# A change to a kernel

A Trainium2 kernel in Tile. Each change is traced through the code before it is run; then its result is given, and at the end why.

## The inputs

From the reference program:

~~~python
D_MODEL = 1024
BATCH = 1
SEQ = 1024
DEPTH = 1
HYENA_WIDTH = D_MODEL // 2
ATTN_WIDTH = D_MODEL - HYENA_WIDTH
ATTN_HEAD_DIM = 64
ATTN_HEADS = ATTN_WIDTH // (2 * ATTN_HEAD_DIM)
IN_WIDTH = 3 * HYENA_WIDTH + 3 * ATTN_WIDTH
FILTER_EMB_DIM = 33
FILTER_ORDER = 64
FILTER_TARGET = 1e-2
FILTER_FAST_DECAY_PCT = 0.3
FILTER_SLOW_DECAY_PCT = 1.5
D_FF = 4 * D_MODEL
ROPE_THETA = 10000.0
Q_BLOCK = 128
NORM_EPS = 1e-6
SUBLN_EPS = 1e-5
kernel_name = 'hybrid_hyena_diffattn_encoder_block'
F32 = jnp.float32
_first_inputs = setup_inputs
_narrow_inputs = setup_inputs
~~~

The reference program's inputs, by name, type and shape:

~~~text
x: float32 [1, 1024, 1024]
attn_pre_gain: float32 [1, 1024]
attn_post_gain: float32 [1, 1024]
w_in: float32 [1, 1024, 3072]
conv_w: float32 [1, 3, 1536]
conv_b: float32 [1, 1536]
filt_w1: float32 [1, 33, 64]
filt_b1: float32 [1, 64]
filt_w2: float32 [1, 64, 64]
filt_b2: float32 [1, 64]
filt_w3: float32 [1, 64, 64]
filt_b3: float32 [1, 64]
filt_w4: float32 [1, 64, 1024]
filt_freq: float32 [1, 64]
filt_bias: float32 [1, 512]
lam_q1: float32 [1, 64]
lam_k1: float32 [1, 64]
lam_q2: float32 [1, 64]
lam_k2: float32 [1, 64]
subln_gain: float32 [1, 128]
w_out: float32 [1, 1024, 1024]
mlp_pre_gain: float32 [1, 1024]
mlp_post_gain: float32 [1, 1024]
w_up: float32 [1, 1024, 4096]
w_down: float32 [1, 4096, 1024]
~~~

## The kernel

This version passes the check below. Parts that the changes do not touch are left out, as marked.

~~~python
import math
import concourse.bass as bass
import concourse.tile as tile
from concourse import mybir
from concourse.masks import make_identity
from concourse._compat import with_exitstack
F32 = mybir.dt.float32
F32R = mybir.dt.float32r
I32 = mybir.dt.int32
AF = mybir.ActivationFunctionType
ALU = mybir.AluOpType
AX = mybir.AxisListType
PSUM = bass.MemoryType.PSUM
P = 128
D = 1024
L = 1024
KT = D // P
HW = 512
NH = 4
DH = 64
NF = 32
EPS = 1e-6
SUB_EPS = 1e-5
# ... lines 24 to 30 stand in the diff
EUV = "VPVPVPVV"
ELV = "PP"
EIV = "PPP"
EYC = "AP"
EWO = "PP"
EWL = "AV"
WL = 5
PSTEP = (11, 12, 15, 16, 19, 20, 23, 24)
VSTEP = (0, 1, 2, 3, 4, 5, 6, 7)
WSTEP = (25, 26, 27, 28, 29, 31, 32, 33)
NB = (1, 3)
LAGW = 2
SPL = (2, 1)
LDI = 3
STK = 3
TAIL = ((0, 0, (0, 1)), (1, 0, (2, 3)), (2, 0, (4, 5)), (3, 0, (6,)), (4, 1, (0, 1, 2, 3)), (5, 0, (7,)), (5, 1, (4, 5, 6, 7)))
LASTCUT = ((0, 512), (512, 256), (768, 256))
ET = mybir.EngineType
MAN = {ET.PE, ET.DVE, ET.Activation}
HALF = math.sqrt(0.5)
LAM_INIT = 0.8 - 0.6 * math.exp(0.0)
MAGIC = 12582912.0
PI_LO = 3.1415925
C1 = 6.28125
C2 = 0.0019350051879882812
C3 = 2.0 * math.pi - C1 - C2
@with_exitstack
def encoder_block(ctx, tc, a, out):
    nc = tc.nc
    mm = nc.tensor.matmul
    act = nc.scalar.activation
    V = nc.vector
    G = nc.gpsimd
    cp = ctx.enter_context(tc.tile_pool(name="cp", bufs=1))
    sm = ctx.enter_context(tc.tile_pool(name="sm", bufs=4))
    S = ctx.enter_context(tc.tile_pool(name="S", bufs=1))
    ps = ctx.enter_context(tc.tile_pool(name="ps", bufs=1, space=PSUM))
    turn = [0]
    NBUF = {"A": 32, "B": 12, "W": 6, "T": 8, "U": 6}
    def slot(tag, shape, dt, name):
        return S.tile(shape, dt, tag=tag, bufs=NBUF[tag], name=name)
    def bank(name, tag=None):
        if tag is None:
            tag = "ttox"[turn[0] % 4]
            turn[0] += 1
        return ps.tile([P, 512], F32, tag=tag, bufs=2 if tag == "t" else 1, name=name)
    def bank2(name):
        return ps.tile([P, 1024], F32, tag="b2", bufs=2, name=name)
    def f32(t):
        return t.bitcast(F32)
    def rsqrt(v, n, name):
        r = sm.tile([P, n], F32, tag=f"rs_r{n}", bufs=2, name=name + "_r")
        h = sm.tile([P, n], F32, tag=f"rs_h{n}", bufs=2, name=name + "_h")
        t = sm.tile([P, n], F32, tag=f"rs_t{n}", bufs=2, name=name + "_t")
        V.tensor_scalar(out=r.bitcast(I32), in0=v.bitcast(I32), scalar1=-0.5, scalar2=1597463007.0,
                        op0=ALU.mult, op1=ALU.add)
        V.tensor_scalar(out=h, in0=v, scalar1=-0.5, scalar2=None, op0=ALU.mult)
        yield
        for _ in range(3):
            V.tensor_tensor(out=t, in0=r, in1=r, op=ALU.mult)
            yield
            V.tensor_tensor(out=t, in0=t, in1=h, op=ALU.mult)
            yield
            V.scalar_tensor_tensor(out=r, in0=t, scalar=1.5, in1=r, op0=ALU.add, op1=ALU.mult)
            yield
        return r
    def mean_rstd(ssq, n, name):
        v = sm.tile([P, n], F32, tag="rs_v", name=name + "_v")
        r = sm.tile([P, n], F32, tag="rs_r", name=name + "_r")
        t = sm.tile([P, n], F32, tag="rs_t", name=name + "_t")
        act(out=t, in_=ssq, func=AF.Sqrt, scale=1.0 / D, bias=eps_t)
        V.tensor_scalar(out=v, in0=ssq, scalar1=-0.5 / D, scalar2=-0.5 * EPS, op0=ALU.mult, op1=ALU.add)
        V.reciprocal(out=r, in_=t)
        if n == 1:
            V.scalar_tensor_tensor(out=t, in0=r, scalar=v, in1=r, op0=ALU.mult, op1=ALU.mult)
        else:
            V.tensor_tensor(out=t, in0=r, in1=r, op=ALU.mult)
            V.tensor_tensor(out=t, in0=t, in1=v, op=ALU.mult)
        V.scalar_tensor_tensor(out=r, in0=t, scalar=1.5, in1=r, op0=ALU.add, op1=ALU.mult)
        return r
    def rounded(eng, out, in_):
        if eng == "A":
            act(out=out, in_=in_, func=AF.Copy)
        else:
            (G if eng == "P" else V).tensor_copy(out=out, in_=in_)
    def less(eng, out, in_, hi):
        (G if eng == "P" else V).tensor_tensor(out=out, in0=in_, in1=f32(hi), op=ALU.subtract)
# ... lines 118 to 121 left out
    ident = cp.tile([P, P], F32, name="ident")
    make_identity(nc, ident)
# ... lines 124 to 128 left out
    def load_x(i):
        xt = slot("T", [P, D], F32, f"x{i}")
        nc.sync.dma_start(out=xt, in_=xv[i])
        xs.append(xt)
# ... lines 133 to 138 left out
    def load_rows():
        nc.sync.dma_start(out=rows[8:44], in_=a["conv_w"].rearrange("o w (k p) -> (o w k) p", p=P))
        nc.sync.dma_start(out=rows[44:56], in_=a["conv_b"].rearrange("o (k p) -> (o k) p", p=P))
        nc.sync.dma_start(out=rows[56:57], in_=a["subln_gain"])
        for n, nm in enumerate(("filt_b1", "filt_b2", "filt_b3", "filt_freq")):
            nc.sync.dma_start(out=rows[57 + n:58 + n].rearrange("o (g f) -> o g f", g=2),
                              in_=a[nm].rearrange("(o g) f -> o g f", g=1).broadcast_to([1, 2, 64]))
    cols = cp.tile([P, 64], F32, name="cols")
    sub8 = cp.tile([P, 1], F32, name="sub8")
    gcols = cp.tile([P, 8], F32, name="gcols")
    def load_cols(t, to):
        n = t.shape[0]
        colp = bank("colp")
        nc.tensor.transpose(out=colp[:, 0:n], in_=t, identity=ident[0:n, 0:n])
        V.tensor_copy(out=to, in_=colp[:, 0:n])
    def pre_gain(k):
        return gcols[:, k:k + 1]
    def conv_w(w, c):
        return cols[:, 8 + w * 12 + c:9 + w * 12 + c]
    def conv_b(c):
        return cols[:, 44 + c:45 + c]
    def col_raw(w, c, name, tag="W"):
        raw = slot(tag, [P, KT, P], F32, name + "_raw")
        nc.sync.dma_start(out=raw, in_=w.rearrange("(k p) n -> p k n", p=P)[:, :, c * P:(c + 1) * P])
        return raw
    def col_split(raw, name, tag="W"):
        return col_split_as(raw, name, tag, [P, KT, P])
    def col_split_as(raw, name, tag, shape, eng="P"):
        hi = slot(tag, shape, F32R, name + "_hi")
        act(out=hi, in_=raw, func=AF.Copy)
        lo = slot(tag, shape, F32R, name + "_lo")
        less(eng, lo, raw, hi)
        return hi, lo
    def col_weights(w, c, name, tag="W"):
# ... lines 173 to 200 stand in the diff
            mm(out=pj[c][:, hf * 512:hf * 512 + 512], lhsT=w[:, k, :], rhs=hT[k][s][hf],
               start=(k == 0 and n == 0), stop=(k == KT - 1 and n == 2))
    def project(c):
        if c not in pj:
            for hf in range(2):
                for k in range(KT):
                    project_k(c, hf, k)
        return pj[c]
    hT = [[[None, None] for _ in range(2)] for _ in range(KT)]
    ssq = cp.tile([P, 8], F32, name="ssq")
    xn = {}
    def square(i):
        xn[i] = slot("U" if i < 4 else "B", [P, D], F32, f"xn{i}")
        act(out=xn[i], in_=xs[i], func=AF.Square, accum_out=ssq[:, i:i + 1])
    def normalize(i0, n):
        r = mean_rstd(ssq[:, i0:i0 + n], n, f"n1_{i0}")
        for i in range(n):
            V.tensor_scalar(out=xn[i0 + i], in0=xs[i0 + i], scalar1=r[:, i:i + 1], scalar2=None, op0=ALU.mult)
    def norm1_t(hf, k):
        tp = bank(f"n1t{hf}_{k}")
        for i in range(4):
            nc.tensor.transpose(out=tp[:, i * P:(i + 1) * P], in_=xn[4 * hf + i][:, k * P:(k + 1) * P], identity=ident)
        hi = slot("A", [P, 512], F32R, f"hT{k}_{hf}_0")
        lo = slot("A", [P, 512], F32R, f"hT{k}_{hf}_1")
        act(out=hi, in_=tp, func=AF.Identity, scale=pre_gain(k))
        V.scalar_tensor_tensor(out=lo, in0=tp, scalar=pre_gain(k), in1=f32(hi), op0=ALU.mult, op1=ALU.subtract)
        hT[k][0][hf], hT[k][1][hf] = hi, lo
    with tc.manual_schedule(engines=MAN | {ET.Pool}):
        raws = {4: col_raw(a["w_in"][0], 4, "wi4"), 8: col_raw(a["w_in"][0], 8, "wi8")}
        load_rows()
        for i in range(4, 8):
            load_x(i)
        for c in (5, 9):
            raws[c] = col_raw(a["w_in"][0], c, f"wi{c}", "B")
# ... lines 235 to 239 left out
        wcols[4] = col_split(raws[4], "wi4")
        for k in range(KT):
            norm1_t(0, k)
            if k == 1:
                wcols[8] = col_split(raws[8], "wi8")
            if k >= LAG:
                project_k(4, 0, k - LAG)
            if k >= LAG2:
                project_k(8, 0, k - LAG2)
            if 2 <= k < 6:
                square(2 + k)
            if k == 5:
                normalize(4, 2)
                load_cols(rows, cols)
                V.tensor_scalar(out=sub8, in0=cols[:, 56:57], scalar1=1.0 - LAM_INIT, scalar2=None, op0=ALU.mult)
        normalize(6, 2)
        for k in range(KT - LAG, KT):
            project_k(4, 0, k)
        for k in range(KT - LAG2, KT):
            project_k(8, 0, k)
        for k in range(KT):
            norm1_t(1, k)
            if k >= LAG:
                project_k(4, 1, k - LAG)
            if k == 3:
                wcols[5] = col_split(raws[5], "wi5", "B")
        for k in range(KT - LAG, KT):
            project_k(4, 1, k)
        wcols[9] = col_split(raws[9], "wi9", "B")
        raws[6] = col_raw(a["w_in"][0], 6, "wi6")
        for k in range(KT):
            project_k(8, 1, k)
        wcols[6] = col_split(raws[6], "wi6")
    def short_conv(c, tag, name):
        pt = project(c)
        o = slot(tag, [P, L], F32, name)
        act(out=o, in_=pt, func=AF.Identity, scale=conv_w(1, c), bias=conv_b(c))
        for (w, od, id_, n) in ((0, 128, 0, 896), (0, 1, 896, 127), (2, 0, 128, 896), (2, 896, 1, 127)):
            V.scalar_tensor_tensor(out=o[:, od:od + n], in0=pt[:, id_:id_ + n], scalar=conv_w(w, c),
                                   in1=o[:, od:od + n], op0=ALU.mult, op1=ALU.add)
        return o
    g_dram = [[tc.dram_tile([P, 2, 512], F32, name=f"gd{u}_{m}") for m in range(4)] for u in range(2)]
    q_dram = [[tc.dram_tile([P, 2, 512], F32, name=f"pq{u}_{m}") for m in range(2)] for u in range(4)]
    fwd = []
    def load_fwd():
        for j in range(4):
            t = slot("B", [P, 2, 2, 2, P], F32R, f"fw{j}")
            G.dma_start(out=t.rearrange("p a b c k -> p (a b c k)"), in_=a["c_fwd"][j])
            fwd.append(t)
    SLOT = [((0, 2, 1, 3)[j % 4], j // 4) for j in range(8)]
    def dft(pt, col, j, cs, rhs):
        for n, (s, o) in enumerate(((0, 0), (0, 1), (1, 0))):
            mm(out=pt[:, col:col + 256], lhsT=fwd[j // 2][:, j % 2, cs, s, :], rhs=rhs(j, o), start=(n == 0), stop=(n == 2))
    RE, IM = slice(0, 256), slice(256, 512)
    ADD, SUB, MUL = ALU.add, ALU.subtract, ALU.mult
    def tt(eng, out, x, y, op):
        (G if eng == "P" else V).tensor_tensor(out=out, in0=x, in1=y, op=op)
    def pairs(name):
        return slot("T", [P, 2, 512], F32, name)
    def copied(pt, name):
        t = slot("T", [P, 512], F32, name)
        nc.scalar.copy(out=t, in_=pt)
        return t
    def sum_diff(bank_of, j, name):
        hi = copied(bank_of(j + 4), f"c{name}{j}")
        lo = bank_of(j)
        t = pairs(f"sd{name}{j}")
        tt("V", t[:, 0, :], lo, hi, ADD)
        tt("V", t[:, 1, :], lo, hi, SUB)
        return t
    def eight(direct, crossed, nm, E):
        ev0 = sum_diff(direct, 0, "e" + nm)
        ev1 = pairs(f"ev1{nm}")
        p6 = copied(direct(6), f"p6{nm}")
        p2 = direct(2)
        tt("V", ev1[:, 0, :], p2, p6, ADD)
        if crossed is None:
            tt("V", ev1[:, 1, RE], p6[:, IM], p2[:, IM], SUB)
            tt("V", ev1[:, 1, IM], p2[:, RE], p6[:, RE], SUB)
        else:
            q6 = copied(crossed(6), f"q6{nm}")
            q2 = crossed(2)
            tt("V", ev1[:, 1, RE], q6[:, RE], q2[:, RE], SUB)
            tt("V", ev1[:, 1, IM], q2[:, IM], q6[:, IM], SUB)
        ex, ey = pairs(f"ex{nm}"), pairs(f"ey{nm}")
        tt(E[0], ex[:, 0, :], ev0[:, 0, :], ev1[:, 0, :], ADD)
        tt(E[0], ex[:, 1, :], ev0[:, 0, :], ev1[:, 0, :], SUB)
        tt(E[1], ey[:, 0, :], ev0[:, 1, :], ev1[:, 1, :], SUB)
        tt(E[1], ey[:, 1, :], ev0[:, 1, :], ev1[:, 1, :], ADD)
        oc = sum_diff(direct, 1, "o" + nm)
        od = sum_diff(direct, 3, "o" + nm)
        if crossed is None:
            op = pairs(f"op{nm}")
            tt(E[2], op, oc, od, ADD)
            tt(E[3], oc, oc, od, SUB)
            o0, a1 = op[:, 0, :], oc[:, 1, :]
            cr0 = (oc[:, 0, IM], oc[:, 0, RE])
            cr1 = (op[:, 1, IM], op[:, 1, RE])
        else:
            tt(E[2], oc[:, 0, :], oc[:, 0, :], od[:, 0, :], ADD)
            tt(E[3], oc[:, 1, :], oc[:, 1, :], od[:, 1, :], SUB)
            qc = sum_diff(crossed, 1, "x" + nm)
            qd = sum_diff(crossed, 3, "x" + nm)
            tt(E[4], qc[:, 0, :], qc[:, 0, :], qd[:, 0, :], SUB)
            tt(E[5], qc[:, 1, :], qc[:, 1, :], qd[:, 1, :], ADD)
            o0, a1 = oc[:, 0, :], oc[:, 1, :]
            cr0 = (qc[:, 0, RE], qc[:, 0, IM])
            cr1 = (qc[:, 1, RE], qc[:, 1, IM])
        nx = pairs(f"nx{nm}")
        tt(E[6], nx[:, 0, :], ex[:, 0, :], o0, ADD)
        tt(E[6], ex[:, 0, :], ex[:, 0, :], o0, SUB)
        tt(E[7], nx[:, 1, RE], ex[:, 1, RE], cr0[0], SUB)
        tt(E[7], nx[:, 1, IM], ex[:, 1, IM], cr0[1], ADD)
        tt(E[7], ex[:, 1, RE], ex[:, 1, RE], cr0[0], ADD)
        tt(E[7], ex[:, 1, IM], ex[:, 1, IM], cr0[1], SUB)
        yield nx, ex
        oo = pairs(f"oo{nm}")
        V.scalar_tensor_tensor(out=oo[:, 0, RE], in0=cr1[0], scalar=-1.0, in1=a1[:, RE], op0=MUL, op1=SUB)
        tt(E[8], oo[:, 0, IM], cr1[1], a1[:, IM], SUB)
        tt(E[8], oo[:, 1, RE], a1[:, RE], cr1[0], SUB)
        tt(E[8], oo[:, 1, IM], a1[:, IM], cr1[1], ADD)
        ny = pairs(f"ny{nm}")
        for n, sg in enumerate((-HALF, HALF)):
            V.scalar_tensor_tensor(out=ny[:, n, :], in0=oo[:, n, :], scalar=sg, in1=ey[:, n, :], op0=MUL, op1=ADD)
        for n, sg in enumerate((HALF, -HALF)):
            V.scalar_tensor_tensor(out=ey[:, n, :], in0=oo[:, n, :], scalar=sg, in1=ey[:, n, :], op0=MUL, op1=ADD)
        yield ny, ey
    def filter_mlp():
# ... lines 368 to 372 left out
        for g in range(2):
            lo = g * 64
            nc.sync.dma_start(out=wbd[lo:lo + 33, 0, lo:lo + 64], in_=a["filt_w1"][0])
            nc.sync.dma_start(out=wbd[lo:lo + 64, 1, lo:lo + 64], in_=a["filt_w2"][0])
            nc.sync.dma_start(out=wbd[lo:lo + 64, 2, lo:lo + 64], in_=a["filt_w3"][0])
            nc.sync.dma_start(out=w4[lo:lo + 64].rearrange("p s c -> p (s c)"), in_=a["filt_w4"][0])
        h = zt
        for n in range(3):
            hp = bank(f"hp{n}")
# ... lines 382 to 384 left out
            V.tensor_scalar(out=ag, in0=hp, scalar1=cols[:, 57 + n:58 + n], scalar2=cols[:, 60:61],
                            op0=ALU.add, op1=ALU.mult)
            V.tensor_scalar(out=kk, in0=ag, scalar1=1.0 / (2.0 * math.pi), scalar2=MAGIC, op0=ALU.mult, op1=ALU.add)
            V.tensor_scalar(out=kk, in0=kk, scalar1=MAGIC, scalar2=None, op0=ALU.subtract)
            for cc in (C1, C2, C3):
                V.scalar_tensor_tensor(out=ag, in0=kk, scalar=-cc, in1=ag, op0=ALU.mult, op1=ALU.add)
# ... lines 391 to 394 left out
        V.tensor_tensor(out=wsd[:, 0, :], in0=w4[:, 0, :], in1=w4[:, 1, :], op=ALU.add)
        V.tensor_tensor(out=wsd[:, 1, :], in0=w4[:, 0, :], in1=w4[:, 1, :], op=ALU.subtract)
        ws = [cp.tile([P, 2, HW], F32R, tag=f"gb{s + 1}", name=f"ws{s}") for s in range(2)]
        rounded("A", ws[0], wsd)
        less("P", ws[1], wsd, ws[0])
        hs = [sm.tile([P, 512], F32R, tag="gr", bufs=2, name=f"h3{g}") for g in range(2)]
        hl = slot("B", [P, 512], F32R, "h3l")
        for g in range(2):
            own, other = slice(64 * g, 64 * g + 64), slice(64 - 64 * g, 128 - 64 * g)
            act(out=hs[g][own], in_=h[own], func=AF.Copy)
            V.tensor_tensor(out=hl[own], in0=h[own], in1=f32(hs[g][own]), op=ALU.subtract)
            G.dma_start(out=hs[g][other], in_=hl[own])
        return hs, ws
    def filter_spectrum(hf):
        dec = []
        for i in range(2):
            t = slot("T", [P, 4, 256], F32, f"dec{hf}_{i}")
            nc.sync.dma_start(out=t, in_=a["c_decay"][4 * i:4 * i + 4, :, hf * 256:hf * 256 + 256].rearrange("t p c -> p t c"))
            dec.append(t)
        fb = slot("T", [1, 256], F32, f"fb{hf}")
        nc.sync.dma_start(out=fb, in_=a["filt_bias"][:, hf * 256:hf * 256 + 256])
        hsd = [[slot("B", [P, 2, 2, 256], F32R, f"hsd{hf}_{j}_{s}") for s in range(2)] for j in range(4)]
        for i in range(8):
            g, n0 = i // 4, (i % 4) * P
            pt = bank(f"hsp{hf}_{i}")
            own = slice(64 * g, 64 * g + 64)
            ptv = pt.rearrange("p (s c) -> p s c", s=2)
            mm(out=ptv, lhsT=hs3[g][:, n0:n0 + P], rhs=ws4[0][:, :, hf * 256:hf * 256 + 256], start=True, stop=False)
            mm(out=ptv, lhsT=hs3[g][own, n0:n0 + P], rhs=ws4[1][own, :, hf * 256:hf * 256 + 256], start=False, stop=True)
            t = slot("T", [P, 2, 256], F32, f"hst{hf}_{i}")
            for s in range(2):
                V.tensor_tensor(out=t[:, s, :], in0=pt[:, s * 256:s * 256 + 256], in1=dec[i // 4][:, i % 4, :], op=ALU.mult)
            if i == 0:
                V.tensor_tensor(out=t[0:1, 0, :], in0=t[0:1, 0, :], in1=fb, op=ALU.add)
            j, rt = SLOT[i]
            act(out=hsd[j][0][:, rt], in_=t, func=AF.Copy)
            less(EHS[i % len(EHS)], hsd[j][1][:, rt], t, hsd[j][0][:, rt])
        nm = f"g{hf}"
        def product(cs):
            def of(j):
                pt = bank(f"{'bo'[cs]}{j}{nm}")
                for s in range(2):
                    dft(pt, 256 * s, j, (cs + s) % 2, lambda j, o: hsd[SLOT[j][0]][o][:, SLOT[j][1], s, :])
                return pt
            return of
        m = 0
        for X in eight(product(0), product(1), nm, EWG[hf]):
# ... lines 442 to 484 stand in the diff
        if step == "mlp":
            hs3, ws4 = filter_mlp()
        elif step in ("s0", "s1"):
            if not fwd:
                load_fwd()
            filter_spectrum(int(step[1]))
        else:
            convs[step] = short_conv(step, "U", f"sc{step}")
            if step >= 8:
# ... lines 494 to 514 stand in the diff
        nc.sync.dma_start(out=rope[i], in_=a["c_rope"][i])
    def turned_by(t, out, pt, table):
        if t == 0:
# ... lines 518 to 533 stand in the diff
            act(out=hi, in_=x_, func=AF.Copy)
            tt("P", lo, x_, y_, SUB)
# ... lines 536 to 551 stand in the diff
        for kh in range(2):
            nm = f"wv{pr}{kh}"
            raw = slot("B", [P, 4, 256], F32, nm + "_raw")
            nc.sync.dma_start(out=raw, in_=a["w_in"][0].rearrange("(k p) n -> p k n", p=P)[:, 4 * kh:4 * kh + 4, 2560 + pr * 256:2816 + pr * 256])
            ws.append(col_split_as(raw, nm, "B", [P, 4, 256], ELV[pr]))
        return ws
    def v_tile(pr, ws, i, pt, col):
        hf, q0 = i // 4, (i % 4) * P
        n = 0
        for k in range(KT):
            for (s, o) in ((0, 0), (1, 0), (0, 1)):
                mm(out=pt[:, col:col + 256], lhsT=hT[k][s][hf][:, q0:q0 + P], rhs=ws[k // 4][o][:, k % 4, :],
                   start=(n == 0), stop=(n == 3 * KT - 1))
                n += 1
    def v_out(pr, i, n, pt):
        if (pr, i // 4) not in vv:
            vv[pr, i // 4] = slot("B", [P, 4, 256], F32, f"v{pr}{i // 4}")
        act(out=vv[pr, i // 4][:, i % 4:i % 4 + n, :].rearrange("p i e -> p (i e)"), in_=pt[:, 0:256 * n], func=AF.Copy)
    wv = [v_weights(0)]
    for i in range(0, 8, 2):
        pt = bank(f"v0_{i}")
        for e in range(2):
            v_tile(0, wv[0], i + e, pt, 256 * e)
        v_out(0, i, 2, pt)
    wv.append(v_weights(1))
    ycat = [[[None, None] for _ in range(2)] for _ in range(8)]
    def ycat_tile(c):
        for hf in range(2):
            for s in range(2):
                ycat[c][hf][s] = slot("A", [P, 512], F32R, f"yc{c}_{hf}{s}")
    inv = {}
    pqs = {}
    def inverse_load(j, hf):
# ... lines 585 to 587 left out
        raw = [slot("A", [P, 512], F32, f"pqr{j}{hf}{kt}") for kt in range(2)]
        for kt in range(2):
            nc.sync.dma_start(out=raw[kt], in_=q_dram[2 * kt + hf][j % 2][:, j // 2, :])
        pqs[j, hf, "raw"] = raw
        pqs[j, hf, 0] = slot("A", [P, 512], F32, f"pqs{hf}{j}")
        pqs[j, hf, 1] = raw[0]
        xg = slot("A", [P, 2, 256], F32, f"xg{j}{hf}")
        for cc in range(2):
            nc.sync.dma_start(out=xg[:, cc].rearrange("p (e r) -> p e r", e=2),
                              in_=x0_dram[2 * hf + cc].rearrange("p (e j r) -> p e j r", e=2, j=4)[:, :, j, :])
        pqs[j, hf] = xg
    def inverse_split(j, hf):
        ra, rb = pqs[j, hf, "raw"]
        q = pqs[j, hf, 0]
        if j == 0:
            tt(EIV[0], q, ra, rb, ADD)
            yield
            tt(EIV[1], ra, ra, rb, SUB)
        elif j == 2:
            tt(EIV[0], q[:, RE], ra[:, RE], rb[:, IM], SUB)
            tt(EIV[0], q[:, IM], ra[:, IM], rb[:, RE], ADD)
            yield
            tt(EIV[1], ra[:, RE], ra[:, RE], rb[:, IM], ADD)
            tt(EIV[1], ra[:, IM], ra[:, IM], rb[:, RE], SUB)
        else:
            sm_, df_ = (IM, RE) if j == 1 else (RE, IM)
            sd = sm.tile([P, 512], F32, tag="gr", bufs=2, name=f"sd{j}{hf}")
            tt(EIV[2], sd[:, df_], rb[:, RE], rb[:, IM], SUB)
            tt(EIV[2], sd[:, sm_], rb[:, RE], rb[:, IM], ADD)
            yield
            if j == 1:
                V.scalar_tensor_tensor(out=q, in0=sd, scalar=HALF, in1=ra, op0=MUL, op1=ADD)
                yield
                V.scalar_tensor_tensor(out=ra, in0=sd, scalar=-HALF, in1=ra, op0=MUL, op1=ADD)
            else:
                for z, sg in ((RE, -HALF), (IM, HALF)):
                    V.scalar_tensor_tensor(out=q[:, z], in0=sd[:, z], scalar=sg, in1=ra[:, z], op0=MUL, op1=ADD)
                    V.scalar_tensor_tensor(out=ra[:, z], in0=sd[:, z], scalar=-sg, in1=ra[:, z], op0=MUL, op1=ADD)
                    yield
    def inverse(j, hf):
        pt = pqs[j, hf, "o"] = bank(f"iv{hf}{j}", "x")
        for cc in range(2):
            for e in range(2):
                for cs in range(2):
                    mm(out=pt[:, cc * 256 + e * P:cc * 256 + e * P + P],
                       lhsT=pqs[j, hf, e][:, cs * 256 + cc * P:cs * 256 + cc * P + P],
                       rhs=inv[j][:, e, cs, :], start=(cs == 0), stop=(cs == 1))
    def inverse_gate(j, hf):
        xg, pt = pqs[j, hf], pqs[j, hf, "o"]
        for cc in range(2):
            V.scalar_tensor_tensor(out=xg[:, cc, :], in0=pt[:, cc * 256:cc * 256 + 256], scalar=1.0 / 1024.0,
                                   in1=xg[:, cc, :], op0=ALU.mult, op1=ALU.mult)
    def inverse_out(j, hf):
        xg = pqs[j, hf]
        for cc in range(2):
            for e in range(2):
                d0, d1 = (ycat[2 * hf + cc][e][s][:, j * P:j * P + P] for s in range(2))
                rounded(EYC[0], d0, xg[:, cc, e * P:e * P + P])
                less(EYC[1], d1, xg[:, cc, e * P:e * P + P], d0)
    lamv = slot("B", [P, 4, DH], F32, "lamv")
    for n, nm in enumerate(("lam_q1", "lam_k1", "lam_q2", "lam_k2")):
        nc.sync.dma_start(out=lamv[:, n, :], in_=a[nm].broadcast_to([P, DH]))
    lsum = cp.tile([P, 2], F32, name="lsum")
    lprod = slot("B", [P, 2, DH], F32, "lprod")
    for n in range(2):
        V.tensor_tensor(out=lprod[:, n, :], in0=lamv[:, 2 * n, :], in1=lamv[:, 2 * n + 1, :], op=ALU.mult)
    V.tensor_reduce(out=lsum, in_=lprod, axis=AX.X, op=ALU.add)
# ... lines 655 to 657 left out
    V.tensor_tensor(out=nlam, in0=lexp[:, 1:2], in1=lexp[:, 0:1], op=ALU.subtract)
    V.tensor_scalar(out=nlam, in0=nlam, scalar1=LAM_INIT, scalar2=None, op0=ALU.subtract)
    stacks = {}
    def load_stacks(hd):
        even = hd % 2 == 0
        for c in range(2):
            q = slot("W" if even else "T", [P, L], F32R, f"stQ{hd}{c}")
            k = slot("W" if even else "B", [P, L], F32R, f"stK{hd}{c}")
            G.dma_start(out=q, in_=qk_dram[0][hd, c])
            G.dma_start(out=k, in_=qk_dram[1][hd, c, 0:1].broadcast_to([2, DH, L]))
            stacks[hd, "Q", c], stacks[hd, "K", c] = q, k
            k = slot("W" if even else "T", [P, L], F32R, f"stk{hd}{c}")
            G.dma_start(out=k, in_=qk_dram[1][hd, c, 1:2].broadcast_to([2, DH, L]))
            stacks[hd, "k", c] = k
    soft = {}
    def score(n):
        hd, qt = divmod(n, 8)
        nm = f"{hd}_{qt}"
        if qt == 0:
            soft[hd, "r0"] = sm.tile([P, 8], F32, tag="r0s", name=f"r0s{hd}")
        soft["m", n] = sm.tile([P, 2], F32, tag="nmax", name="nm" + nm)
        soft["r", n] = sm.tile([P, 2], F32, tag="r1", name="r1" + nm)
        soft["s", n] = [bank2(f"s{e}_{nm}") for e in range(2)]
        qs = slice(qt * P, qt * P + P)
        halves = [slice(kh * 512, kh * 512 + 512) for kh in range(2)]
        for e in range(2):
            for z, part in enumerate("Kk"):
# ... lines 685 to 687 left out
    def exponential(n, e):
        hd, qt = divmod(n, 8)
        nmax = soft["m", n]
        V.tensor_reduce(out=nmax[:, e:e + 1], in_=soft["s", n][e], axis=AX.X, op=ALU.max, negate=True)
        pc = slot("U", [P, L], F32, f"p{e}_{n}")
# ... lines 693 to 697 left out
        V.reciprocal(out=r1[:, 1:2], in_=r1[:, 0:1])
    def ratio(n):
        hd, qt = divmod(n, 8)
        r1 = soft["r", n]
        V.scalar_tensor_tensor(out=r1[:, 1:2], in0=r1[:, 1:2], scalar=nlam, in1=soft[hd, "r0"][:, qt:qt + 1],
                               op0=ALU.mult, op1=ALU.mult)
    def mix(n):
        pp, r1 = [soft["p", n, e] for e in range(2)], soft["r", n]
        V.scalar_tensor_tensor(out=pp[0], in0=pp[1], scalar=r1[:, 1:2], in1=pp[0], op0=ALU.mult, op1=ALU.add)
    def weights_t(n):
        wt = soft["wt", n] = slot("T", [P, 2, 512], F32, f"wt{n}")
        tps = [bank(f"wtp{n}{g}", "t") for g in range(2)]
        for g in range(2):
            for i in range(4):
                nc.tensor.transpose(out=tps[g][:, i * P:(i + 1) * P],
                                    in_=soft["p", n, 0][:, (4 * g + i) * P:(4 * g + i + 1) * P], identity=ident)
        for g in range(2):
            act(out=wt[:, g, :], in_=tps[g], func=AF.Copy)
    def values(n):
        h, i = divmod(n, 4)
        hd = h // 2
        if i == 0:
            soft["ov", h] = bank(f"o{h}", "o")
            if h % 2 == 0:
                soft["ss", hd] = sm.tile([P, 8], F32, tag="oss", name=f"oss{hd}")
        wt = soft["wt", n]
        for k in range(KT):
            mm(out=soft["ov", h][:, i * P:(i + 1) * P], lhsT=wt[:, k // 4, (k % 4) * P:(k % 4) * P + P],
               rhs=vv[hd // 2, k // 4][:, k % 4, (hd % 2) * P:(hd % 2) * P + P], start=(k == 0), stop=(k == 7))
    def values_out(n):
        h, i = divmod(n, 4)
# ... lines 729 to 733 left out
        if i == 3:
            act(out=osb[:, 0, :], in_=op, func=AF.Copy)
    def norm_scale(hd, hfs):
        n, c0 = 4 * len(hfs), 4 * hfs[0]
        v = sm.tile([P, n], F32, tag=f"rs_v{n}", bufs=2, name=f"vsl{hd}{c0}")
        r0s = soft[hd, "r0"][:, c0:c0 + n]
        V.scalar_tensor_tensor(out=v, in0=r0s, scalar=SUB_EPS, in1=r0s, op0=ALU.mult, op1=ALU.mult)
        yield
        V.scalar_tensor_tensor(out=v, in0=soft["ss", hd][:, c0:c0 + n], scalar=1.0 / P, in1=v, op0=ALU.mult, op1=ALU.add)
        yield
        r = yield from rsqrt(v, n, f"sl{hd}{c0}")
        for z, hf in enumerate(hfs):
            osb = soft["o", 2 * hd + hf]
            V.tensor_tensor(out=osb[:, 1, :].rearrange("p (i e) -> p i e", i=4),
                            in0=osb[:, 0, :].rearrange("p (i e) -> p i e", i=4),
                            in1=r[:, 4 * z:4 * z + 4].rearrange("p (i o) -> p i o", o=1).broadcast_to([P, 4, P]),
                            op=ALU.mult)
            if z + 1 < len(hfs):
                yield
    def norm_t(h):
        tp = soft["ot", h] = bank(f"ot{h}", "x")
        for i in range(4):
            nc.tensor.transpose(out=tp[:, i * P:(i + 1) * P], in_=soft["o", h][:, 1, i * P:(i + 1) * P], identity=ident)
    def norm_hi(h):
        hd, hf = divmod(h, 2)
        if hf == 0:
            ycat_tile(4 + hd)
        act(out=ycat[4 + hd][hf][0], in_=soft["ot", h], func=AF.Copy, scale=sub8)
    def norm_lo(h):
        yd = ycat[4 + h // 2][h % 2]
        V.scalar_tensor_tensor(out=yd[1], in0=soft["ot", h], scalar=sub8, in1=f32(yd[0]), op0=MUL, op1=SUB)
    wo = {}
    def out_weights(k, eng):
        tag = "WWWBBUUU"[k]
        wo[k] = [slot(tag, [P, D], F32R, f"wo{k}{s}") for s in range(2)]
        hi, lo = wo[k]
        for h_ in range(2):
            sl = slice(h_ * 512, h_ * 512 + 512)
            raw = sm.tile([P, 512], F32, tag="gr", bufs=2, name=f"wo_raw{k}{h_}")
            nc.sync.dma_start(out=raw, in_=a["w_out"][0, k * P:(k + 1) * P, sl])
            rounded(eng[0], hi[:, sl], raw)
            less(eng[1], lo[:, sl], raw, hi[:, sl])
# ... lines 776 to 779 left out
    def out_product(i, cs):
        hf, q0 = i // 4, (i % 4) * P
        if i not in mixed:
            mixed[i] = bank2(f"mix{i}")
        for c in cs:
            for n, (s, o) in enumerate(((0, 0), (0, 1), (1, 0))):
# ... lines 786 to 791 left out
    def at(n, fn, *args):
        plan.setdefault(n, []).append((fn, args))
    def run(n, *fns):
        for fn, args in plan.get(n, ()):
            if fn in fns:
                fn(*args)
    def start(fn, *args):
        slow[fn, args] = fn(*args)
    def tick():
        for key in list(slow):
            try:
                next(slow[key])
                return
            except StopIteration:
                del slow[key]
    def finish(fn, *args):
        for _ in slow.pop((fn, args), ()):
# ... lines 809 to 816 left out
    def v_second(i):
        pt = soft["v1", i] = bank(f"v1_{i}", "x")
# ... lines 819 to 836 left out
        hd, hf = divmod(h, 2)
# ... lines 838 to 852 left out
    with tc.manual_schedule(engines=MAN):
# ... lines 854 to 901 left out
        junk = sm.tile([P, D], mybir.dt.bfloat16, tag="gr", bufs=2, name=f"ms{i}")
        junks[i] = junk
        act(out=junk, in_=mixed[i], func=AF.Square, accum_out=sq[:, 0:1])
        V.tensor_tensor(out=t, in0=mixed[i], in1=gb1, op=ALU.mult)
        r = mean_rstd(sq[:, 0:1], 1, f"pn{i}")
        V.scalar_tensor_tensor(out=xt, in0=t, scalar=r, in1=xt, op0=ALU.mult, op1=ALU.add)
# ... lines 908 to 911 left out
        V.tensor_tensor(out=t, in0=xt, in1=gb2, op=ALU.mult)
        r = mean_rstd(sq[:, 1:2], 1, f"n2{i}")
        V.tensor_scalar(out=t, in0=t, scalar1=r, scalar2=None, op0=ALU.mult)
    def norm2_t(i):
        hf, q0 = i // 4, (i % 4) * P
# ... lines 917 to 932 left out
        hf, q0 = i // 4, (i % 4) * P
# ... lines 934 to 940 left out
    def up(f, hf):
        if f not in ups:
            ups[f] = (bank2(f"up{f}"), [slot("B", [P, L], F32R, f"g{f}_{s}") for s in range(2)])
        pt, gt = ups[f]
        hi, lo = wcols["up", f]
# ... lines 946 to 950 left out
    def up_out(f, hf):
        pt, gt = ups[f]
        sl = slice(hf * 512, hf * 512 + 512)
        gr = sm.tile([P, 512], F32, tag="gr", bufs=2, name=f"gr{f}{hf}")
        act(out=gr, in_=pt[:, sl], func=AF.Relu)
        V.tensor_tensor(out=gr, in0=pt[:, sl], in1=gr, op=ALU.mult)
# ... lines 957 to 965 left out
    def down_weights(f):
        if f not in draw:
            down_raw(f)
        raw = draw.pop(f)
        hi, lo = downs[f] = [slot("BTUU"[f % 4], [P, D], F32R, f"wd{f}{s}") for s in range(2)]
# ... lines 971 to 976 left out
    with tc.manual_schedule(engines=MAN | {ET.Pool}):
# ... lines 978 to 1021 left out
        for hf in range(2):
# ... lines 1023 to 1028 left out
    for c in range(NC):
        wd, gs = [], []
# ... lines 1031 to 1043 left out
        for i in range(8):
# ... lines 1045 to 1048 left out
            order = [(ft, n, z) for ft in range(4) for n in range(3) for z in range(len(parts))]
# ... lines 1050 to 1061 left out
                junk = sm.tile([P, D], mybir.dt.bfloat16, tag="gr", bufs=2, name=f"os_{i}")
            for z, (m0, w) in enumerate(parts):
                ys = yacc[i][m0 // 512][:, m0 % 512:m0 % 512 + w]
                pt = pd[m0 // 512][:, m0 % 512:m0 % 512 + w]
# ... lines 1066 to 1086 left out
def _constants():
# ... lines 1088 to 1092 left out
    def parts(m):
        hi = _round12(m)
# ... lines 1095 to 1120 left out
    co, si = np.cos(ang), np.sin(ang)
# ... lines 1122 to 1143 left out
~~~

## The check

Each version is built for the chip and then run in the instruction-level simulator with its race detector on. The run must end, and the outputs must be finite and agree with the reference within bounds. A version can fail by a data race, a semaphore race, a deadlock, NaN or inf, wrong values, a read of memory that it has not written, or a refusal by the build. The simulator fills memory that was never written with NaN and refuses most reads of bytes that still belong to an earlier tile. Tile gives a tile its slot at its first write; tiles of one tag take their slots in the order in which the code first writes them, while other ready work may be reordered; a deadlock over slots is found when the kernel is built. The race detector takes semaphore waits and drains, with what follows from them, as order. Queue order serves between TensorE's matmuls and transposes, except in the row-tile case below; on another engine it does not order a compute instruction's write after an earlier compute instruction's read, whatever the distance. It also counts as data races, when nothing orders them, two engines on one PSUM bank and 32-partition quadrant, reads included; two matmuls from different row tiles of one tiling mode into one bank and quadrant; and two Pool instructions in which different Q7 cores both read or both write the same 16 partitions, the cores being counted from each operand's start partition. A wait on an engine's compute instruction covers its earlier compute instructions. Most reads of SBUF or PSUM bytes last written under another tensor's name are refused, padding included.

## Change 1, to the kernel above

~~~diff
--- before.py
+++ after.py
@@ -24,7 +24,7 @@
 ORDER = (4, 8, "mlp", 5, 9, "s0", 6, 10, "s1", 7, 11)
 LAG = 2
 LAG2 = 4
-PRE = 1
+CONV_LAG = 8.0
 EHS = "PV"
 EWG = ("VPPVVVVVV", "PPVVVVVVV")
 EWU = ("V" * 9, "V" * 9)
@@ -173,28 +173,26 @@
         return col_split(col_raw(w, c, name, tag), name, tag)
     wcols = {}
     pj = {}
-    def pair_weights(t, pr):
+    def pair_raw(t, pr):
         c0 = 1536 + 512 * t + 256 * pr
         raws = []
         for kh in range(2):
             raw = slot("W", [P, 4, 256], F32, f"wq{t}{pr}{kh}_raw")
             nc.sync.dma_start(out=raw, in_=a["w_in"][0].rearrange("(k p) n -> p k n", p=P)[:, 4 * kh:4 * kh + 4, c0:c0 + 256])
             raws.append(raw.rearrange("p k (g z j) -> p z (k g) j", z=2, j=32))
-        for z in range(2):
-            hi = slot("W", [P, KT, P], F32R, f"wq{t}{pr}{z}_hi")
-            lo = slot("W", [P, KT, P], F32R, f"wq{t}{pr}{z}_lo")
-            for kh in range(2):
-                hv, lv = (x[:, 4 * kh:4 * kh + 4, :].rearrange("p k (g j) -> p (k g) j", j=32) for x in (hi, lo))
-                act(out=hv, in_=raws[kh][:, z], func=AF.Copy)
-                less("P", lv, raws[kh][:, z], hv)
-            wcols["qk", t, pr, z] = hi, lo
+        return raws
+    def pair_split(raws, t, pr, z):
+        hi = slot("W", [P, KT, P], F32R, f"wq{t}{pr}{z}_hi")
+        lo = slot("W", [P, KT, P], F32R, f"wq{t}{pr}{z}_lo")
+        for kh in range(2):
+            hv, lv = (x[:, 4 * kh:4 * kh + 4, :].rearrange("p k (g j) -> p (k g) j", j=32) for x in (hi, lo))
+            act(out=hv, in_=raws[kh][:, z], func=AF.Copy)
+            less("P", lv, raws[kh][:, z], hv)
+        wcols["qk", t, pr, z] = hi, lo
     def project_k(c, hf, k):
         if c not in pj:
             if c not in wcols:
-                if type(c) is tuple:
-                    pair_weights(c[1], c[2])
-                else:
-                    wcols[c] = col_weights(a["w_in"][0], c, f"wi{c}")
+                wcols[c] = col_weights(a["w_in"][0], c, f"wi{c}")
             pj[c] = bank2("pj" + "".join(map(str, c)) if type(c) is tuple else f"pj{c}")
         hi, lo = wcols[c]
         for n, (w, s) in enumerate(((hi, 0), (hi, 1), (lo, 0))):
@@ -442,43 +440,126 @@
             for t in X:
                 nc.sync.dma_start(out=g_dram[hf][m], in_=t)
                 m += 1
+    T256, T512, T1024 = 0.42, 0.7, 1.25
     def conv_unit(hf, uv):
-        c0 = hf * 256
-        def direct(j):
-            pt = bank(f"b{j}u{hf}")
+        c0, nm = hf * 256, f"u{hf}"
+        bk, cp_ = {}, {}
+        def fetch(j, copy=None):
+            pt = bk[j] = bank(f"b{j}{nm}")
             for cs in range(2):
                 dft(pt, cs * 256, j, cs, lambda j, o: uv[SLOT[j][0]][o][:, SLOT[j][1], c0:c0 + 256])
-            return pt
-        for kt, X in enumerate(eight(direct, None, f"u{hf}", EWU[hf])):
-            unit_product(kt, hf, X)
-            yield
-    def unit_product(kt, hf, X):
+            if copy:
+                cp_[j] = sm.tile([P, 512], F32, tag="cpy", bufs=3, name=f"{copy}{j}{nm}")
+                nc.scalar.copy(out=cp_[j], in_=pt)
+        def sum_diff_(j, name):
+            t = pairs(f"sd{name}{j}")
+            tt("V", t[:, 0, :], bk[j], cp_[j + 4], ADD)
+            yield T512
+            tt("V", t[:, 1, :], bk[j], cp_[j + 4], SUB)
+            yield T512
+            return t
+        def filters(kt):
+            out = []
+            for m in range(2):
+                g = slot("T", [P, 2, 2, 256], F32, f"G{m}{nm}{kt}")
+                nc.sync.dma_start(out=g.rearrange("p s c n -> p s (c n)"), in_=g_dram[hf][2 * kt + m])
+                out.append(g)
+            return out
+        fetch(4, "ce")
+        fetch(0)
+        fetch(6, "p")
+        fetch(2)
+        ev0 = yield from sum_diff_(0, "e" + nm)
+        fetch(5, "co")
+        fetch(1)
+        ev1 = pairs(f"ev1{nm}")
+        p2, p6 = bk[2], cp_[6]
+        tt("V", ev1[:, 0, :], p2, p6, ADD)
+        yield T512
+        tt("V", ev1[:, 1, RE], p6[:, IM], p2[:, IM], SUB)
+        yield T256
+        tt("V", ev1[:, 1, IM], p2[:, RE], p6[:, RE], SUB)
+        yield T256
+        fetch(7, "co")
+        fetch(3)
+        dft_done[0] = hf
+        ex, ey = pairs(f"ex{nm}"), pairs(f"ey{nm}")
+        for t, n, w, op in ((ex, 0, 0, ADD), (ex, 1, 0, SUB), (ey, 0, 1, SUB), (ey, 1, 1, ADD)):
+            tt("V", t[:, n, :], ev0[:, w, :], ev1[:, w, :], op)
+            yield T512
+        gs = filters(0)
+        oc = yield from sum_diff_(1, "o" + nm)
+        od = yield from sum_diff_(3, "o" + nm)
+        op_ = pairs(f"op{nm}")
+        tt("V", op_, oc, od, ADD)
+        yield T1024
+        tt("V", oc, oc, od, SUB)
+        yield T1024
+        o0, a1 = op_[:, 0, :], oc[:, 1, :]
+        cr0 = (oc[:, 0, IM], oc[:, 0, RE])
+        cr1 = (op_[:, 1, IM], op_[:, 1, RE])
+        nx = pairs(f"nx{nm}")
+        tt("V", nx[:, 0, :], ex[:, 0, :], o0, ADD)
+        yield T512
+        tt("V", ex[:, 0, :], ex[:, 0, :], o0, SUB)
+        yield T512
+        for o_, i_, c_, op in ((nx, RE, 0, SUB), (nx, IM, 1, ADD), (ex, RE, 0, ADD), (ex, IM, 1, SUB)):
+            tt("V", o_[:, 1, i_], ex[:, 1, i_], cr0[c_], op)
+            yield T256
+        yield from unit_product(0, hf, (nx, ex), gs)
+        gs = filters(1)
+        oo = pairs(f"oo{nm}")
+        V.scalar_tensor_tensor(out=oo[:, 0, RE], in0=cr1[0], scalar=-1.0, in1=a1[:, RE], op0=MUL, op1=SUB)
+        yield T256
+        tt("V", oo[:, 0, IM], cr1[1], a1[:, IM], SUB)
+        yield T256
+        tt("V", oo[:, 1, RE], a1[:, RE], cr1[0], SUB)
+        yield T256
+        tt("V", oo[:, 1, IM], a1[:, IM], cr1[1], ADD)
+        yield T256
+        ny = pairs(f"ny{nm}")
+        for o_, sgs in ((ny, (-HALF, HALF)), (ey, (HALF, -HALF))):
+            for n, sg in enumerate(sgs):
+                V.scalar_tensor_tensor(out=o_[:, n, :], in0=oo[:, n, :], scalar=sg, in1=ey[:, n, :], op0=MUL, op1=ADD)
+                yield T512
+        yield from unit_product(1, hf, (ny, ey), gs)
+    def unit_product(kt, hf, X, gs):
         u = 2 * kt + hf
         nm = f"u{hf}{kt}"
         for m in range(2):
-            g = slot("T", [P, 2, 2, 256], F32, f"G{m}{nm}")
-            nc.sync.dma_start(out=g.rearrange("p s c n -> p s (c n)"), in_=g_dram[hf][2 * kt + m])
+            g = gs[m]
             x = X[m].rearrange("p s (c n) -> p s c n", c=2)
             t2 = slot("T", [P, 2, 2, 256], F32, f"t2{m}{nm}")
             for c in range(2):
-                G.tensor_tensor(out=t2[:, :, c, :], in0=x[:, :, 1 - c, :], in1=g[:, :, 1, :], op=ALU.mult)
+                V.tensor_tensor(out=t2[:, :, c, :], in0=x[:, :, 1 - c, :], in1=g[:, :, 1, :], op=ALU.mult)
+                yield T512
             for c in range(2):
                 V.tensor_tensor(out=x[:, :, c, :], in0=x[:, :, c, :], in1=g[:, :, 0, :], op=ALU.mult)
+                yield T512
             V.tensor_tensor(out=x[:, :, 0, :], in0=x[:, :, 0, :], in1=t2[:, :, 0, :], op=ALU.subtract)
+            yield T512
             V.tensor_tensor(out=x[:, :, 1, :], in0=x[:, :, 1, :], in1=t2[:, :, 1, :], op=ALU.add)
+            yield T512
         ab = slot("T", [P, 2, 512], F32, f"ab{nm}")
         df = slot("T", [P, 2, 512], F32, f"df{nm}")
         y0, y1, y2, y3 = (X[m][:, s] for m, s in ((0, 0), (1, 0), (1, 1), (0, 1)))
         V.tensor_tensor(out=ab[:, 0, :], in0=y0, in1=y1, op=ALU.add)
+        yield T512
         V.tensor_tensor(out=ab[:, 1, :], in0=y2, in1=y3, op=ALU.add)
+        yield T512
         V.tensor_tensor(out=df[:, 0, :], in0=y0, in1=y1, op=ALU.subtract)
+        yield T512
         V.tensor_tensor(out=df[:, 1, 0:256], in0=y3[:, 256:512], in1=y2[:, 256:512], op=ALU.subtract)
+        yield T256
         V.tensor_tensor(out=df[:, 1, 256:512], in0=y2[:, 0:256], in1=y3[:, 0:256], op=ALU.subtract)
+        yield T256
         pq = [slot("T", [P, 2, 512], F32, f"pq{m}{nm}") for m in range(2)]
         for m, t in ((0, ab), (1, df)):
-            G.tensor_tensor(out=pq[m][:, 0, :], in0=t[:, 0, :], in1=t[:, 1, :], op=ALU.add)
-            G.tensor_tensor(out=pq[m][:, 1, :], in0=t[:, 0, :], in1=t[:, 1, :], op=ALU.subtract)
+            V.tensor_tensor(out=pq[m][:, 0, :], in0=t[:, 0, :], in1=t[:, 1, :], op=ALU.add)
+            yield T512
+            V.tensor_tensor(out=pq[m][:, 1, :], in0=t[:, 0, :], in1=t[:, 1, :], op=ALU.subtract)
             nc.sync.dma_start(out=q_dram[u][m], in_=pq[m])
+            yield T512
     uvT = []
     convs = {}
     for step in ORDER:
@@ -494,21 +575,22 @@
                 x1c = convs[step - 4]
                 V.tensor_tensor(out=x1c, in0=x1c, in1=convs[step], op=ALU.mult)
                 uvT.append(x1c)
-    for z in range(PRE):
-        project(("qk", 0, 0, z))
     uv = [[slot("B", [P, 2, HW], F32R, f"uv{j}_{s}") for s in range(2)] for j in range(4)]
-    for n, j in enumerate((4, 0, 6, 2, 5, 1, 7, 3)):
-        tp = bank(f"uvt{j}")
-        for c in range(4):
-            nc.tensor.transpose(out=tp[:, c * P:(c + 1) * P], in_=uvT[c][:, j * P:(j + 1) * P], identity=ident)
-        hi, lo = (uv[SLOT[j][0]][s][:, SLOT[j][1], :] for s in range(2))
-        act(out=hi, in_=tp, func=AF.Copy)
-        if EUV[n] == "V":
-            less("V", lo, tp, hi)
-        else:
-            raw = sm.tile([P, 512], F32, tag="gr", bufs=2, name=f"uvr{j}")
-            act(out=raw, in_=tp, func=AF.Copy)
-            less("P", lo, raw, hi)
+    def turn_uv():
+        order = (4, 0, 6, 2, 5, 1, 7, 3)
+        tps = {}
+        def turn(j):
+            tp = tps[j] = bank(f"uvt{j}")
+            for c in range(4):
+                nc.tensor.transpose(out=tp[:, c * P:(c + 1) * P], in_=uvT[c][:, j * P:(j + 1) * P], identity=ident)
+            act(out=uv[SLOT[j][0]][0][:, SLOT[j][1], :], in_=tp, func=AF.Copy)
+        turn(order[0])
+        for n, j in enumerate(order):
+            if n + 1 < 8:
+                turn(order[n + 1])
+            hi, lo = (uv[SLOT[j][0]][s][:, SLOT[j][1], :] for s in range(2))
+            less("V", lo, tps[j], hi)
+            yield T512
     qk_dram = [tc.dram_tile([NH, 2, 2, DH, L], F32, name=f"qk{t}") for t in range(2)]
     rope = [cp.tile([P, L], F32, tag=f"gb{i + 1}", name=f"rope{i}") for i in range(2)]
     for i in range(2):
@@ -518,16 +600,39 @@
             V.scalar_tensor_tensor(out=out, in0=pt, scalar=DH ** -0.5, in1=table, op0=MUL, op1=MUL)
         else:
             V.tensor_tensor(out=out, in0=pt, in1=table, op=MUL)
-    def rotary(t, pr):
+    x0_dram = [tc.dram_tile([P, L], F32, name=f"x0d{c}") for c in range(4)]
+    dft_done = [-1]
+    clock = {"PE": 0.0, "DVE": CONV_LAG}
+    beside = []
+    def step_pe(us):
+        clock["PE"] += us
+        while beside and clock["DVE"] < clock["PE"]:
+            try:
+                clock["DVE"] += next(beside[0])
+            except StopIteration:
+                beside.pop(0)
+    def vector(us):
+        clock["DVE"] = max(clock["DVE"], clock["PE"]) + us
+    def stream(c, marks):
+        for n in range(16):
+            for fn in marks.get(n, ()):
+                fn()
+            project_k(c, n // 8, n % 8)
+            step_pe(0.68)
+        return pj[c]
+    def rotary_a(t, pr, pa):
         nm = f"{t}{pr}"
-        pa = project(("qk", t, pr, 0))
         ac, as_ = (slot("U", [P, L], F32, f"a{x}{nm}") for x in "cs")
         turned_by(t, ac, pa, rope[0])
         turned_by(t, as_, pa, rope[1])
-        pb = project(("qk", t, pr, 1))
+        vector(2 * T1024)
+        return ac, as_
+    def rotary_b(t, pr, pb, ac, as_):
+        nm = f"{t}{pr}"
         bs, bc = (slot("U", [P, L], F32, f"b{x}{nm}") for x in "sc")
         turned_by(t, bs, pb, rope[1])
         turned_by(t, bc, pb, rope[0])
+        vector(4 * T1024)
         for z, (x_, y_, op) in enumerate(((ac, bs, SUB), (bc, as_, ADD))):
             tt("V", x_, x_, y_, op)
             hi, lo = y_.bitcast(F32R), x_.bitcast(F32R)
@@ -536,16 +641,35 @@
             for s_, half in enumerate((hi, lo)):
                 nc.sync.dma_start(out=qk_dram[t][2 * pr:2 * pr + 2, :, s_, 32 * z:32 * z + 32, :].rearrange("h c j l -> (h c) j l"),
                                   in_=f32(half))
-    for n in range(4):
-        pr, t = divmod(n, 2)
-        rotary(t, pr)
-        if t == 0:
-            unit = conv_unit(pr, uv)
-        next(unit)
-    x0_dram = [tc.dram_tile([P, L], F32, name=f"x0d{c}") for c in range(4)]
-    for c in range(4):
-        o = short_conv(c, "U", f"x0_{c}")
-        nc.sync.dma_start(out=x0_dram[c], in_=o)
+    with tc.manual_schedule(engines=MAN):
+        beside += [turn_uv(), conv_unit(0, uv), conv_unit(1, uv)]
+        todo = [(t, pr) for pr in range(2) for t in range(2)]
+        raws = {todo[0]: pair_raw(*todo[0])}
+        pair_split(raws[todo[0]], *todo[0], 0)
+        def next_raw(n):
+            if n < 4:
+                raws[todo[n]] = pair_raw(*todo[n])
+            else:
+                raws[0] = col_raw(a["w_in"][0], 0, "wi0")
+        def next_split(n):
+            if n < 4:
+                pair_split(raws[todo[n]], *todo[n], 0)
+            else:
+                wcols[0] = col_split(raws[0], "wi0")
+        for n, (t, pr) in enumerate(todo):
+            pa = stream(("qk", t, pr, 0), {4: [lambda: pair_split(raws[t, pr], t, pr, 1), lambda: next_raw(n + 1)]})
+            ab_ = rotary_a(t, pr, pa)
+            pb = stream(("qk", t, pr, 1), {6: [lambda: next_split(n + 1)]})
+            rotary_b(t, pr, pb, *ab_)
+        def x0_next(c):
+            wcols[c] = col_split(col_raw(a["w_in"][0], c, f"wi{c}"), f"wi{c}")
+        for c in range(4):
+            stream(c, {4: [lambda: x0_next(c + 1)]} if c < 3 else {})
+            o = short_conv(c, "U", f"x0_{c}")
+            vector(3.0)
+            nc.sync.dma_start(out=x0_dram[c], in_=o)
+        while beside:
+            step_pe(1.0)
     vv = {}
     def v_weights(pr):
         ws = []
~~~

### Trace

1. Hunks in order.
- Constants: `PRE` goes, `CONV_LAG = 8.0` comes.
- `pair_weights` becomes `pair_raw` plus `pair_split` (tag W, 6 slots).
- `conv_unit` is rewritten as a generator yielding times: banks from `bank`, tag T tiles, and a new `sm` tag `"cpy"`, `bufs=3`, [P,512] F32.
- `unit_product` takes `gs`; its Pool operations move to DVE.
- The uv turning becomes the generator `turn_uv`. Its `lo` now always reads PSUM on DVE.
- `rotary` splits into `rotary_a` and `rotary_b` (tag U, 6 slots). `stream` interleaves `project_k` with `beside` under `manual_schedule(engines=MAN)`.
- The x0 convolutions move into the same block.

2. Names. `wcols["qk", t, pr, z]` must exist before `project_k` runs, since the fallback there is now `col_weights` only. z=0 is split before the loop and afterwards by `next_split(n + 1)` in the previous pb stream. z=1 is split at mark 4 of the pa stream. `wcols[0]` comes from `next_split(4)`, and 1 to 3 come from `x0_next`. The lambdas read `t, pr, n, c` while the stream is running, before the loop variables move. `x0_dram` is made before use. All names are defined.

3. Tag W, 6 slots. Before the loop: raw 2 + z0 hi/lo 2 = 4. At mark 4, z1 hi/lo gives 6. The raws end with the z1 split, and the next raws take their places: 6. In the pb stream at mark 6, `next_split` needs 2, and the z0 pair ended with step 15 of pa. On the next trip, z0' 2 + raws' 2 + z1' 2 = 6, the earlier z1 pair having ended. The x0 part needs at most hi/lo 2 + raw 1 + hi/lo 2 = 5. It closes.

4. Tag U, 6 slots. Do the four `uvT` tiles block the rotary? They fill 4, and `ac, as_` fill 6. `bs, bc` need two `uvT` slots, so all eight turns must stand earlier in the PE order. DVE clock 8.0; PE passes it at step 12 (8.16). Nexts occur at 8.16, 8.84, 9.52, 10.2 and 10.88, five in all, so six turns are written. `vector(2.5)` puts DVE at about 14.0. In pb, steps at 14.28 and 14.96 write turns seven and eight. `rotary_b` comes at 21.76. No circular wait arises. Later trips reuse slots once the `qk_dram` DMAs end.

5. PSUM. Tags: t 2 + o 1 + x 1 + b2 2×2 = 8 banks. A unit fetches 4, 0, 6, 2 into four successive banks. `fetch(5)` takes the bank of 4, whose copy is written. `fetch(1)` takes that of 0, after both operations of `sum_diff_(0)`. `fetch(7)` takes that of 6, freed by its copy, and `fetch(3)` that of 2, whose last read is the `ev1[:, 1, IM]` line. If the cycle starts inside the t pair, the older t tile is still the copied or finished one. In `turn_uv`, two tiles are open at a time. For b2, pa is read by `rotary_a` before the following pair needs its slot. No order of this manual stream needs a later reader.

6. Copies. `cp_[4]`, `cp_[6]` and `cp_[5]` fill the three cpy slots. By `fetch(5)`, copy 4 is already finished with. `cp_[7]` comes after 6's last reader. Three slots serve: 6 and 5 live, then 5 and 7.

7. Tag T, 8 slots. At `op_`: ex, ey, g0, g1, oc, od, op = 7. od ends, nx comes: 7. First t2: 8. The second t2 follows the ends of g0 and the first t2. ab and df: ey, oc, op, ex, nx, ab, df = 7. pq: ey, oc, op, ab, df, pq0, pq1 = 7. `filters(1)` needs two, and ab and df have ended, giving 7; oo is the eighth. ny follows the ends of oc and op. It fits exactly, without a cycle.

8. Operand legality. DVE `less("V", lo, tps[j], hi)` has one PSUM and one SBUF input. `bk[j]` with `cp_` likewise. `ev1` reads p2 (PSUM) and p6 (SBUF). Two PSUM inputs never meet, so the one-PSUM-input rule of the PSUM page of the Trainium skill holds. The moved `t2` and `pq` operations read SBUF only.

9. Space. The new tag `"cpy"` costs 3 × 2048 = 6144 bytes per partition. Does it fit? S, from `NBUF`:
- A: 32 × 2048 = 65536 (`[P, 512]` F32).
- B: 12 × 4096 = 49152.
- W: 6 × 4096 = 24576.
- T: 8 × 4096 = 32768.
- U: 6 × 4096 = 24576.
Sum: 196608.
cp: gb1 and gb2, each [P,2,512] or [P,L] F32, 8192; ident 512; cols 256. Sum: 205568.
sm: `gr`, 2 × 2048 = 4096. Sum: 209664, without gcols, ssq or the norm statistics.

10. The SBUF page of the Trainium skill gives 224 KiB active less 16 KiB of DMA descriptor scratch, about 208 KiB, which is 212992 bytes. The earlier version leaves at most 3328 bytes on these printed terms. The new one reaches 209664 + 6144 = 215808, which is 2816 over before the small tiles are counted.

11. Does the change give anything back? The removed `uvr` tiles used tag `gr`, which still serves `hs`, `sd`, `wo_raw`, `gr{f}{hf}` and `junk`, so it keeps both slots. `NBUF` is unchanged. The pools `cp`, `sm` and `S` are entered on `ctx` for the whole kernel, so `cpy` cannot share bytes with a later phase. No line offsets the 6144 bytes. The limit is stated as approximate, which leaves some doubt.

12. DRAM order. `q_dram[u][m]` is written before `inverse_load` reads it. The `while beside` loop drains both units before the block ends, including `pq` of unit 1. That closes.

13. Weighing. The slot and bank orders close; T, at eight of eight, is closed by the end of ab and df before `filters(1)`. The space total exceeds the usable partition by 2816 bytes or more on every schedule, and the build would meet it before anything runs. The forecast is a refusal for lack of SBUF space; the remaining doubt is the exact size of the reserve.

Verdict before the run: the build refuses it (chance of passing: 36 in 100).

### Result

The version was refused by the build.

~~~text
ValueError: Not enough space for pool "S" with 192 kb per partition, max_allocated=0 in MemoryType.SB. There was 187.3125 kb per partition left
  Pool allocated at kernel.py:66
  line 1265, in kernel: encoder_block(tc, args, out)
~~~

## Trying a fix

Steps 9 to 11 found it: `"cpy"` adds 6 kb, while pool "S" asks 192 kb of the 187.3125 left, 4.6875 short. Dropping `"cpy"` leaves 193.3125. Its copies need a home: two live at most, so `gr`'s two slots, idle in this phase, serve.

~~~diff
--- before.py
+++ after.py
@@ -450,5 +450,5 @@
                 dft(pt, cs * 256, j, cs, lambda j, o: uv[SLOT[j][0]][o][:, SLOT[j][1], c0:c0 + 256])
             if copy:
-                cp_[j] = sm.tile([P, 512], F32, tag="cpy", bufs=3, name=f"{copy}{j}{nm}")
+                cp_[j] = sm.tile([P, 512], F32, tag="gr", bufs=2, name=f"{copy}{j}{nm}")
                 nc.scalar.copy(out=cp_[j], in_=pt)
         def sum_diff_(j, name):
~~~

`S` then has 1.3125 kb to spare. Copy 5 takes 4's slot after both operations of `sum_diff_(0)`, copy 7 takes 6's after the `ev1[:, 1, IM]` line; those readers stand earlier in the code. The `hs` tiles in `gr` end with `s1`; `sd` comes later. The new risk is a wait for these readers; the larger one is a slot or bank cycle that the space refusal hid, with T full at eight. Chance of passing: 77 in 100.

The patched version passed the check.

The pass confirms that the shortage is gone and that two `gr` slots serve the copies without a deadlock or race in the simulator; it was not run on a chip. The patch cures the fault for the check and keeps the interleaving that the change introduces. It gives up the third slot: copy 5 now waits for both readers of copy 4. No other printed place needs mending.

## Why change 1 failed

The deciding rule is that the slots of all SBUF pools open at the same time must fit in one SBUF partition together. The build enforces it, and the figure of about 208 KiB usable on the SBUF page of the Trainium skill agrees. Tiles of one tag can reuse its slots in a later phase, but a new tag such as `"cpy"` holds bytes of its own throughout, because `cp`, `sm` and `S` stay open on `ctx`. Before the change the copies of `eight` lay in tag T, inside `S`, so they needed no bytes of their own.

On a chip. The build refuses this version, so no program exists and nothing reaches a chip.

The trace in hindsight. Steps 9 to 11 decided it and hold: 6144 new bytes, `S` at 196608, and no line that gives bytes back.

Step 10 comes to 2816 bytes over, and the message shows 4800 short. The other 1984 bytes, if the limit is exactly 212992, are likely mostly the small tiles that step 9 set aside. The bound of at most 3328 bytes spare before the change holds; the message implies 1344.

The result settles the doubt in step 11 about the approximate limit. The order of readers in step 6 already shows that two slots are enough. The slot and bank orders of steps 3 to 5 and 7 agree with the pass of the patched version; in the failing version nothing was run.

To carry over. When a change gives a tile a new tag in an SBUF pool, multiply its slots by its bytes per partition and add that to the sum of all SBUF pools open at the same time. With `S` alone at 192 KiB, a 6 KiB tag for short-lived copies was enough to be refused, while an existing tag of the same slot size, idle in that phase, cost no space.
